# A change to a kernel

A Trainium2 kernel in raw Bass. Each change is traced through the code before it is run; then its result is given, and at the end why.

## The inputs

From the reference program:

~~~python
D_MODEL = 1024
BATCH = 1
SEQ = 512
DEPTH = 1
HEAD_DIM = 64
BRANCH_WIDTH = 8 * HEAD_DIM
RWKV_HEADS = BRANCH_WIDTH // HEAD_DIM
RWKV_WIDTH = BRANCH_WIDTH
RWKV_W_LORA = 64
RWKV_A_LORA = 64
RWKV_G_LORA = 128
RWKV_LN_EPS = 64e-5
NSA_HEADS = BRANCH_WIDTH // HEAD_DIM
NSA_KV_GROUPS = 2
NSA_WIDTH = BRANCH_WIDTH
NSA_KV_WIDTH = NSA_KV_GROUPS * HEAD_DIM
CMP_STRIDE = 16
CMP_LEN = 2 * CMP_STRIDE
CMP_HIDDEN = 256
SEL_BLOCK = 64
SEL_TOPK = 16
SEL_OVERLAP_W = (1.0, 2.0, 2.0, 2.0, 1.0)
SEL_FORCE_SCORE = 1e4
NSA_WINDOW = 512
Q_BLOCK = 128
SWA_HEADS = BRANCH_WIDTH // HEAD_DIM
SWA_KV_HEADS = 2
SWA_WIDTH = BRANCH_WIDTH
SWA_KV_WIDTH = SWA_KV_HEADS * HEAD_DIM
SWA_WINDOW = 128
REL_BUCKETS = 32
REL_MAX_DIST = 1024
FFN_HIDDEN = ((8 * D_MODEL + 3 * 256 - 1) // (3 * 256)) * 256
N_BRANCHES = 3
NORM_EPS = 1e-6
NEG_INF = -1e30
RWKV_COLS = 3 * RWKV_WIDTH + RWKV_W_LORA + RWKV_A_LORA + RWKV_G_LORA
NSA_COLS = NSA_WIDTH + 6 * NSA_KV_WIDTH + 3 * NSA_HEADS
~~~

The reference program's inputs, by name, type and shape:

~~~text
x: float32 [1, 512, 1024]
norm_pre_mix: float32 [1, 1024]
norm_post_mix: float32 [1, 1024]
norm_pre_ffn: float32 [1, 1024]
norm_post_ffn: float32 [1, 1024]
w_in: float32 [1, 1024, 6936]
rwkv_mu: float32 [1, 1792]
rwkv_w0: float32 [1, 512]
rwkv_w2: float32 [1, 64, 512]
rwkv_a0: float32 [1, 512]
rwkv_a2: float32 [1, 64, 512]
rwkv_g2: float32 [1, 128, 512]
rwkv_k_k: float32 [1, 512]
rwkv_k_a: float32 [1, 512]
rwkv_r_k: float32 [1, 8, 64]
rwkv_ln_w: float32 [1, 512]
rwkv_ln_b: float32 [1, 512]
nsa_pe_k: float32 [1, 32, 64]
nsa_pe_v: float32 [1, 32, 64]
nsa_ck_w1: float32 [1, 2048, 256]
nsa_ck_w2: float32 [1, 256, 64]
nsa_cv_w1: float32 [1, 2048, 256]
nsa_cv_w2: float32 [1, 256, 64]
swa_sinks: float32 [1, 8]
rel_bias: float32 [32, 16]
w_branch: float32 [1, 3, 512, 1024]
w_out: float32 [1, 1024, 1024]
ffn_w_gate: float32 [1, 1024, 2816]
ffn_w_up: float32 [1, 1024, 2816]
ffn_w_down: float32 [1, 2816, 1024]
~~~

## The kernel

This version passes the check below. Parts that the changes do not touch are left out, as marked.

~~~python
import numpy as np
import concourse.bass as bass
from concourse import mybir
F32 = mybir.dt.float32
F32R = mybir.dt.float32r
ALU = mybir.AluOpType
ACT = mybir.ActivationFunctionType
AX = mybir.AxisListType
T, D, P = 512, 1024, 128
HD, NH = 64, 8
BW = NH * HD
KC = D // P
# ... lines 13 to 17 left out
NCMP = T // 16 - 1
WIN = 128
C = 64
CH = 256
NEG = -1e30
EPS, LN_EPS = 1e-6, 64e-5
BUCKET0 = list(range(16)) + [16, 21, 27, 35, 46, 59, 77, 99, 128, 166, 216, 280, 363, 470]
PAR = {}
_row = 0
for _name, _n in (("g_pre_mix", 8), ("g_post_mix", 8), ("g_pre_ffn", 8), ("g_post_ffn", 8), ("mu", 14), ("w0", 4),
# ... lines 28 to 41 left out
def constants():
    con = np.zeros((P, NCON + 4 * P), np.float32)
    s, t = np.arange(P)[:, None], np.arange(P)[None, :]
    put = lambda name, x: con.__setitem__((slice(None), slice(CON[name], CON[name] + x.shape[1])), x)
# ... lines 46 to 66 left out
JOBS = []
# ... lines 68 to 72 left out
NS0 = len(JOBS)
AT = {job[:3]: n for n, job in enumerate(JOBS)}
for _n in (0, 1, 2, 3, 6, 7, 8, 9, 10):
    JOBS.append(("nsa", _n, 0, 8))
NSA_LAST = len(JOBS) - 1
SW0 = len(JOBS)
for _n in range(6):
    JOBS.append(("swa", _n, 0, 8))
GS = 3
_gates = [("gate", _i, 0, 8) for _i in list(range(3 * GS, 3 * KC)) + list(range(3 * GS))]
JOBS += _gates[:3 * (KC - GS)]
GC0 = len(JOBS)
JOBS += _gates[3 * (KC - GS):]
MERGE0 = len(JOBS)
for _d in range(KC):
    for _b in range(3):
        JOBS.append(("branch", 3 * _d + _b, 0, 4))
OUT0 = len(JOBS)
for _n in range(KC):
    JOBS.append(("out", _n, 0, 8))
FF0 = len(JOBS)
for _f in range(NF):
    JOBS.append(("ffg", _f, 0, 8))
    JOBS.append(("ffu", _f, 0, 8))
DN0 = len(JOBS)
ND = NF
for _n in range(ND):
# ... lines 100 to 106 stand in the diff
HOME = {OUT0 + 2: NSPL, OUT0 + 3: NSPL + 1, OUT0 + 4: NSPL + 2, OUT0 + 5: NSPL + 3, FF0: NSPL, FF0 + 1: NSPL + 1,
        DN0 + 18: NSPL + 4, DN0 + 19: NSPL + 5}
FREE = {OUT0 + 2: OUT0, OUT0 + 3: OUT0, OUT0 + 4: OUT0, OUT0 + 5: OUT0, OUT0 + 6: OUT0 + 1, OUT0 + 7: OUT0 + 2,
        FF0: OUT0 + 3, FF0 + 1: OUT0 + 4, FF0 + 2: FF0, FF0 + 3: FF0,
        DN0 + 18: DN0, DN0 + 19: DN0, DN0 + 20: DN0 + 17, DN0 + 21: DN0 + 18}
def is_cmp(n):
    return JOBS[n][0] == "cmp"
def group_of(n):
    return sum(not is_cmp(m) for m in range(n))
DENSE = [n for n in range(NJ) if not is_cmp(n)]
CMPS = [n for n in range(NJ) if is_cmp(n)]
def slot_of(n):
    return NSPL + 6 if is_cmp(n) else HOME.get(n, group_of(n) % NSPL)
def slot_free(n):
    if is_cmp(n):
        return CMPS[CMPS.index(n) - 1] + 1 if n > CMPS[0] else 0
    g = group_of(n)
    return FREE.get(n, DENSE[g - NSPL] + 1 if g >= NSPL else 0)
def width_of(n):
    return 8 if is_cmp(n) else JOBS[n][3]
def loaded_value(n):
    return 16 * sum(LOADS[m] for m in range(n % NRAW, n + 1, NRAW))
FILL = []
PT_UP = len(FILL); FILL += [4, 4, 8, 8, 20]
PT_CP = []
# ... lines 132 to 134 left out
STEPS = []
# ... lines 136 to 147 left out
_ends = np.cumsum([j[3] for j in JOBS[NS0:MERGE0]])
# ... lines 149 to 152 left out
for _f in FILL:
    _k += _f
    DONE.append(NS0 + int(np.sum(_ends <= _k)))
assert DONE[-1] == MERGE0
FILLED = np.cumsum(FILL)
ATT_JOB = NS0 + int(np.sum(_ends - 8 < FILLED[PT_ATT - 1] + 8))
assert all(j[3] == 8 for j in JOBS[ATT_JOB - 1:MERGE0])
# ... lines 160 to 167 left out
def build(nc, x, w_in, w_branch, w_out, w_gate, w_up, w_down, w2, a2, g2, ck1, ck2, cv1, cv2, sinks, rel_bias,
          par1, par2, con, hot, out):
    base = 16512
    class Region:
        def __init__(self, at):
            self.at = at
        def take(self, name, shape, dt=F32):
            n = (4 * int(np.prod(shape[1:])) + 31) // 32 * 32
            t = nc.alloc_sbuf_tensor_at(name, list(shape), dt, offset=self.at)
# ... lines 177 to 186 left out
    WHI = per.take("WHI", [P, NSPL, 8, P], F32R)
    WLO = per.take("WLO", [P, NSPL, 8, P], F32R)
    HHI = per.take("HHI", [P, KC, T], F32R)
    HLO = per.take("HLO", [P, KC, T], F32R)
# ... lines 191 to 217 left out
    XTOK0 = at("XTOK0", 76, [P, 4, D])
# ... lines 219 to 251 left out
    MHI = at("MHI", 0, [P, KC, T], F32R)
    MLO = at("MLO", 72, [P, KC, T], F32R)
# ... lines 254 to 275 left out
    OMU = MISC[:, 80:94]
    NSNK = MISC[:, 72:80]
    FSS, FSTD, FBIAS, FRINV = (MISC[:, a:b] for a, b in ((46, 54), (54, 58), (58, 62), (62, 66)))
    OSS, OSTD, OBIAS, ORINV, XSS, XRINV = (MISC[:, a:b] for a, b in (
        (18, 26), (26, 30), (30, 34), (34, 38), (38, 42), (42, 46)))
    DIAG = SSUM[:, :].rearrange("p (t n) -> p t n", t=4)
    assert Z + 132.9 * KB <= 229344, (Z + 132.9 * KB)
    ident, bones, ones = CONP[:, 0:128], CONP[:, 128:256], CONP[:, 256:384]
    def mask(name, n=128):
        c = CON[name] - NCONP
        return MASK[:, c:c + n]
    def par(name, i):
        return PARC[:, PAR[name] + i:PAR[name] + i + 1]
    bias_rows = nc.dram_tensor("bias_rows", (8, 1024), F32, kind="Internal").ap()
    spilled = nc.dram_tensor("spilled", (len(SPILLED), P, T), F32, kind="Internal").ap()
    def stage(n):
        e = SPILLED.index(n)
        return SQ[:, e % NSTAGE, :]
    psum = [nc.alloc_psum_tensor(f"ps{n}", [P, T], F32) for n in range(8)]
    DB, R = psum[0:2], psum[2:8]
    DB4 = [DB[0], DB[1], R[0], R[1]]
    def head_cols(n, jj, sink=0):
        w = keys_of(n) + sink
        return slice(w * jj, w * jj + w)
    def out_bank(t, dh):
# ... lines 301 to 306 stand in the diff
        s = slot_of(n)
        if s < NSPL:
            return WHI[:, s, :, :], WLO[:, s, :, :]
        if s < NSPL + 4:
            return XWHI[:, s - NSPL, :, :], XWLO[:, s - NSPL, :, :]
        if s < NSPL + 6:
            return YWHI[:, s - NSPL - 4, :, :], YWLO[:, s - NSPL - 4, :, :]
        return CHI[:, :, :], CLO[:, :, :]
    sem = lambda name: nc.alloc_semaphore(name)
    con_in, x_in, par_in, wsmall_in, hot_in = sem("con_in"), [sem(f"x_in{t}") for t in range(4)], sem("par_in"), sem("wsmall_in"), sem("hot_in")
    tb_in, tbs_in, g2_in, cw2_in, rows_out = sem("tb_in"), sem("tbs_in"), sem("g2_in"), sem("cw2_in"), sem("rows_out")
    w_loaded = [sem(f"w_loaded{s}") for s in range(NRAW)]
    spill_out = [sem(f"spill_out{e}") for e in range(NSTAGE)]
    swq_in, gates_in = sem("swq_in"), [sem(f"gates_in{s}") for s in range(2)]
    w_hi, w_lo, dense_done, dense_evac = sem("w_hi"), sem("w_lo"), sem("dense_done"), sem("dense_evac")
    prow_T, prow_ok, rel_mm, rel_ok, rel_tbl = sem("prow_T"), sem("prow_ok"), sem("rel_mm"), sem("rel_ok"), sem("rel_tbl")
    rel_in = sem("rel_in")
    xT_done, xsq_ok, xlo_ok, xsum_ok = sem("xT_done"), sem("xsq_ok"), sem("xlo_ok"), sem("xsum_ok")
    xhigh_ok = sem("xhigh_ok")
    norm_ss, norm_std, norm_rinv = sem("norm_ss"), sem("norm_std"), sem("norm_rinv")
    mixed_ok, tanh_ok, eps_ok = sem("mixed_ok"), sem("tanh_ok"), sem("eps_ok")
    zmm_done, sig_ok = sem("zmm_done"), sem("sig_ok")
    kk_raw, kk_sq, kk_ss, kk_rinv, kk_bc, kk_ok = (sem(s) for s in (
        "kk_raw", "kk_sq", "kk_ss", "kk_rinv", "kk_bc", "kk_ok"))
    selt_in, selt_ok = sem("selt_in"), sem("selt_ok")
# ... lines 332 to 358 left out
    def job_sources(n):
        kind, i, part, _ = JOBS[n]
        every, full = slice(0, P), slice(0, {"cmp": CH, "out": T, "down": T}.get(kind, P))
        if kind in ("nsa", "swa") and i < 4:
            c = (NSA0 if kind == "nsa" else SWA0) + HD * i
            return [(every, slice(0, HD), chunked(w_in, c, HD)), (every, slice(HD, P), chunked(w_in, c + 4 * HD, HD))]
# ... lines 365 to 376 left out
        if kind == "branch":
            heads = w_branch[i % 3].rearrange("(g j d) n -> g d j n", g=2, d=HD)
            return [(slice(HD * g, HD * g + HD), full, heads[g][:, :, P * (i // 3):P * (i // 3) + P]) for g in range(2)]
# ... lines 380 to 386 left out
    def spilled_before(eng, n):
        jobs = [m for m in SPILLED if m < n]
        for s in spill_out:
            mine = [m for m in jobs if spill_sem(m) is s]
            if mine:
                eng.wait_ge(s, 16 * len(mine))
    def raw_of(n):
        slot = WRAW[:, n % NRAW, 0:width_of(n), :]
        wide = {"cmp": CH, "out": T, "down": T}.get(JOBS[n][0])
        return slot.rearrange("p k n -> p (k n)").rearrange("p (k n) -> p k n", n=wide) if wide else slot
    class Chain:
        def __init__(self, eng, name):
            self.eng, self.sem, self.n = eng, nc.alloc_semaphore(name), 0
        def do(self, ins):
            self.n += 1
            ins.then_inc(self.sem, 1)
        def link(self, ins):
            self.do(ins)
            self.eng.wait_ge(self.sem, self.n)
        def settle(self):
            self.eng.wait_ge(self.sem, self.n)
    selt = con[0:64, CON["selT"]:CON["selT"] + 4 * P].rearrange("h (m p) -> h m p", m=4)
    block = nc.Block()
    with block:
        @block.sync
# ... lines 412 to 422 stand in the diff
                    sp.dma_start(MASK[:, :], con[:, NCONP:NCON]).then_inc(hot_in, 16)
                if n == 3:
                    sp.dma_start(SELT[0][:, :, :], selt).then_inc(selt_in, 16)
                    sp.dma_start(WA[0:64, :], w2).then_inc(wsmall_in, 16)
                    sp.dma_start(WA[64:128, :], a2).then_inc(wsmall_in, 16)
                if n - 4 in SPILLED:
                    sp.wait_ge(dense_evac, group_of(n - 4) + 1)
                    sp.dma_start(spilled[SPILLED.index(n - 4)], stage(n - 4)).then_inc(spill_sem(n - 4), 16)
                if n == ATT_JOB + 3:
                    sp.wait_ge(gn_ok, 4)
                    spilled_before(sp, SW0 + 6)
                    sp.dma_start(SWQ[:, :, :], spilled[0:6].rearrange("b p t -> p b t")).then_inc(swq_in, 16)
                for d in range(GS, KC):
                    if n == MERGE0 + max(1, 3 * (d - 2)):
                        sp.wait_ge(pv_mm, NSA_STEPS)
                        if d >= 5:
                            sp.wait_ge(mt_ok, d - 4)
                        spilled_before(sp, GC0)
                        at0, e0 = 3 * d % 15, 6 + 3 * (d - GS)
                        sp.dma_start(GATES[:, at0:at0 + 3, :], spilled[e0:e0 + 3].rearrange("b p t -> p b t"))\
                            .then_inc(gates_in[(d - GS) % 2], 16)
                if n >= NRAW:
                    sp.wait_ge(w_lo, n - NRAW + 1)
                for part, cols, src in job_sources(n):
                    sp.dma_start(raw_of(n)[part, :, cols], src).then_inc(w_loaded[n % NRAW], 16)
            sp.wait_ge(dense_done, OUT0)
# ... lines 449 to 451 left out
            with sp.Fori(0, NF // 2) as i:
                for u in range(4):
                    n = FF0 + u
                    sp.wait_ge(w_lo, i * 4 + (n - NRAW + 1))
# ... lines 456 to 459 left out
            for n in range(DN0, NJ):
                sp.wait_ge(w_lo, n - NRAW + 1)
                for part, cols, src in job_sources(n):
                    sp.dma_start(raw_of(n)[part, :, cols], src).then_inc(w_loaded[n % NRAW], 16)
            for t in range(4):
                for dh in range(2):
                    sp.wait_ge((fin_pool, fin_dve)[dh], t + 1)
                    cols = slice(T * dh, T * dh + T)
                    sp.dma_start(out.rearrange("(t p) d -> p t d", p=P)[:, t, cols], OTOK[:, t, cols])\
# ... lines 469 to 471 left out
        def _(pool):
# ... lines 473 to 475 left out
            def lo_part(n, chunks):
                hi, lo = split_of(n)
                return pool.tensor_tensor(lo[:, 0:chunks, :], WRAW[:, n % NRAW, 0:chunks, :],
                                          hi[:, 0:chunks, :].bitcast(F32), ALU.subtract)
            def hi_part(n, k0, k1):
                return pool.tensor_copy(WHI[:, slot_of(n), k0:k1, :], WRAW[:, n % NRAW, k0:k1, :])
            def whole_tile(n):
                if n in POOL_HI:
                    pool.wait_ge(w_loaded[n % NRAW], loaded_value(n))
                    pool.wait_ge(dense_done, slot_free(n))
                    hi_part(n, 0, width_of(n)).then_inc(w_hi, 1)
                pool.wait_ge(w_hi, n + 1)
                lo_part(n, width_of(n)).then_inc(w_lo, 1)
            for n in range(ATT_JOB):
                whole_tile(n)
            split = {"at": int(_ends[ATT_JOB - NS0 - 1]), "pieces": 0}
            def split_upto(count):
                while split["at"] < min(count, int(_ends[-1])):
                    n = NS0 + int(np.sum(_ends <= split["at"]))
                    k = 8 - (int(_ends[n - NS0]) - split["at"])
                    if k == 0:
                        pool.wait_ge(w_loaded[n % NRAW], loaded_value(n))
                        pool.wait_ge(dense_done, slot_free(n))
                    hi = hi_part(n, k, k + 2)
# ... lines 500 to 503 left out
                    else:
                        hi.then_inc(w_hi, 1)
                        pool.wait_ge(w_hi, n + 1)
                    lo = pool.tensor_tensor(WLO[:, slot_of(n), k:k + 2, :], WRAW[:, n % NRAW, k:k + 2, :],
                                            WHI[:, slot_of(n), k:k + 2, :].bitcast(F32), ALU.subtract)
                    if k == 6:
                        lo.then_inc(w_lo, 1)
# ... lines 511 to 515 left out
            def weigh(n):
# ... lines 517 to 523 left out
                for g in range(2):
                    for jj in range(len(j)):
                        u = len(j) * g + jj
                        at0 = head_cols(n, jj, kind == "swa").start
                        e, rd = EB[:, n % 3, g, at0:at0 + keys_of(n)], STAT[:, n % 4, 2, u:u + 1]
# ... lines 529 to 545 left out
            for n in range(MERGE0, FF0):
                whole_tile(n)
            for u in range(4):
                if u == 2:
                    pool.wait_ge(xtok_in, 16)
                    for n in range(8):
                        t, cols = n // 2, slice(T * (n % 2), T * (n % 2) + T)
                        pool.wait_ge(ox_ok, n + 1)
                        pool.tensor_tensor(X1TOK[:, t, cols], OX[:, t % 2, cols], XTOK[:, t, cols], ALU.add).then_inc(x1_ok, 1)
                pool.wait_ge(w_hi, FF0 + u + 1)
                lo_part(FF0 + u, 8).then_inc(w_lo, 1)
            with pool.Fori(0, NF // 2 - 1) as i:
                for u in range(4, 8):
                    pool.wait_ge(w_hi, i * 4 + (FF0 + u + 1))
                    lo_part(FF0 + u, 8).then_inc(w_lo, 1)
            for n in range(DN0, NJ):
                pool.wait_ge(w_hi, n + 1)
                lo_part(n, 8).then_inc(w_lo, 1)
            for t in range(4):
                pool.wait_ge(dn_ox, 2 * t + 1)
                pool.tensor_tensor(OTOK[:, t, 0:T], OTOK[:, t, 0:T], X1TOK[:, t, 0:T], ALU.add).then_inc(fin_pool, 1)
        @block.scalar
        def _(act):
            act.dma_start(CONP[:, :], con[:, 0:NCONP]).then_inc(con_in, 16)
            act.dma_start(PRAW[0:NPAR1, 0, :], par1).then_inc(par_in, 16)
            act.dma_start(PRAW[0:NPAR2, 1, :], par2).then_inc(par_in, 16)
            act.wait_ge(eps_ok, 1)
            act.activation(MISC[:, 70:72], EPSC, ACT.Sqrt)
            def hi_part(n):
# ... lines 575 to 581 stand in the diff
            def x_square(t):
                act.wait_ge(x_in[t], 16)
# ... lines 584 to 596 stand in the diff
            def x_high(kv):
                act.wait_ge(xf_ok, 4 * kv + 4)
                act.activation(XHI[kv][:, :, :], XF[kv][:, :, :], ACT.Copy).then_inc(xhi_ok, 1)
            for n in range(2, NS0):
                hi_part(n)
                if n == 5:
                    act.wait_ge(rel_ok, 1)
                    act.dma_start(bias_rows, VR[:, :]).then_inc(rows_out, 16)
                if n == AT["rwkv", 4, 0]:
                    x_high(0)
                if n == AT["rwkv", 5, 0]:
                    act.wait_ge(selt_in, 16)
                    act.activation(SELR[0][:, :, :], SELT[0][:, :, :], ACT.Copy).then_inc(selt_ok, 1)
                if n == AT["rwkv", 7, 0]:
                    x_high(1)
                if n == AT["rwkv", 9, 0]:
                    for m in range(4):
                        act.wait_ge(kk_raw, m + 1)
                        act.activation(TMP[:, m, :], KK[:, m, :], ACT.Square).then_inc(kk_sq, 1)
                if n == AT["rwkv", 10, 0]:
                    act.wait_ge(kk_ss, 1)
                    act.activation(HROOT[0], R[5][0:32, :], ACT.Sqrt).then_inc(norm_std, 1)
            act.wait_ge(mixed_ok, 13)
            act.activation(RW[0:64, 12, :], RW[0:64, 12, :], ACT.Tanh).then_inc(tanh_ok, 1)
            act.wait_ge(rows_out, 16)
            for m in range(4):
                hi_part(NS0 + m)
                act.wait_ge(zmm_done, m + 1)
                act.activation(CUM[:, m, :], R[(2 * m) % 4][:, :], ACT.Sigmoid, bias=par("w0", m)).then_inc(sig_ok, 1)
                act.activation(AA[:, m, :], R[(2 * m + 1) % 4][:, :], ACT.Sigmoid, bias=par("a0", m)).then_inc(sig_ok, 1)
# ... lines 627 to 630 left out
            def chunk_exps(cp):
                at0 = slice(cp * P, (cp + 1) * P)
                act.activation(E1[:, :, :], CUM[:, :, at0], ACT.Exp).then_inc(exp_ok, 1)
                act.activation(E2[:, :, :], CUM[:, :, at0], ACT.Exp, scale=-1.0).then_inc(exp_ok, 1)
            act.wait_ge(cum_ok, 4)
            chunk_exps(0)
            for cp in range(4):
# ... lines 638 to 645 left out
                for lv in range(1, 6):
                    for c in range(2):
                        slots = slice(4 * c, 4 * c + 4)
# ... lines 649 to 678 left out
            act.activation(HROOT[1], R[0][0:32, :], ACT.Sqrt, scale=1.0 / HD, bias=EPSC[0:32, 1:2]).then_inc(norm_std, 1)
# ... lines 680 to 684 left out
            act.activation(HT[:, :, :], HT[:, :, :], ACT.Tanh, scale=0.7978845608028654).then_inc(hg_t, 1)
            for m in range(4):
                act.wait_ge(gn_n, m + 1)
                act.activation(TMP[:, m, :], TMP[:, m, :], ACT.Identity, scale=par("ln_w", m),
                               bias=par("ln_b", m)).then_inc(gn_aff, 1)
# ... lines 690 to 697 left out
            def exps(n):
# ... lines 699 to 707 left out
                for g in range(2):
                    act.wait_ge(sc_ok, 2 * n + g + 1)
                    for jj in range(len(j)):
                        u, cols = len(j) * g + jj, head_cols(n, jj, kind == "swa")
                        last = act.activation(EB[:, n % 3, g, cols], EB[:, n % 3, g, cols], ACT.Exp, scale=-1.0,
# ... lines 713 to 736 left out
            hi_part(MERGE0)
            hi_part(MERGE0 + 1)
            act.wait_ge(dense_evac, group_of(MERGE0 - 1) + 1)
            n = MERGE0 + 2
            for d in range(KC):
                if d >= GS:
                    act.wait_ge(gates_in[(d - GS) % 2], 16 * ((d - GS) // 2 + 1))
                for b in range(3):
                    i = 3 * d % 15 + b
                    act.activation(GATES[:, i, :], GATES[:, i, :], ACT.Sigmoid).then_inc(gsig_ok, 1)
                    hi_part(n)
# ... lines 748 to 751 left out
            for n in range(OUT0 + 2, FF0):
                hi_part(n)
            act.wait_ge(dense_done, OUT0 + 4)
# ... lines 755 to 758 left out
            hi_part(FF0)
            hi_part(FF0 + 1)
            def out_stats(t):
                if t < 3:
                    act.wait_ge(out_t, t + 1)
                else:
                    act.wait_ge(dense_done, FF0)
# ... lines 766 to 769 left out
                act.activation(OSTD[:, t:t + 1], OSS[:, 4 + t:5 + t], ACT.Sqrt, scale=1.0 / D,
# ... lines 771 to 775 left out
            def h2_high(h):
                act.wait_ge(x1T, 2 * h + 2)
                for k in range(KC):
                    act.activation(HHI[:, k, 256 * h:256 * h + 256], x1_block(h, k), ACT.Identity,
                                   scale=par("g_pre_ffn", k)).then_inc(h2hi_ok, 1)
# ... lines 781 to 791 left out
            act.activation(XRINV, XSS, ACT.Sqrt, scale=1.0 / D, bias=EPSC[:, 0:1]).then_inc(norm_std, 1)
            hi_part(FF0 + 2)
            hi_part(FF0 + 3)
            def hi_loop(n, i, chunks):
                act.wait_ge(w_loaded[n % NRAW], i * 16 + loaded_value(n))
                act.wait_ge(dense_done, i * 4 + (n - NSPL + 1))
                act.activation(WHI[:, n % NSPL, 0:chunks, :], WRAW[:, n % NRAW, 0:chunks, :],
                               ACT.Copy).then_inc(w_hi, 1)
# ... lines 800 to 820 left out
            hi_part(DN0)
            ffn_act(1, i)
            for n in range(DN0 + 1, NJ):
                if n == DN0 + 18:
                    act.wait_ge(ff_lo, NF)
                hi_part(n)
                if n == DN0 + 13:
                    act.wait_ge(dense_done, DN0 + 11)
# ... lines 829 to 833 left out
            for t in range(4):
# ... lines 835 to 840 left out
                act.activation(FSTD[:, t:t + 1], FSS[:, 4 + t:5 + t], ACT.Sqrt, scale=1.0 / D,
                               bias=FBIAS[:, t:t + 1]).then_inc(dn_std, 1)
        @block.vector
        def _(dve):
# ... lines 845 to 847 left out
            def evac_rinv(n, dst):
                dve.wait_ge(dense_done, n + 1)
                return dve.tensor_tensor(dst, DB[group_of(n) % 2][:, :], RINV[:, :], ALU.mult)
            def evac(n):
# ... lines 852 to 855 left out
                if kind in ("nsa", "swa") and i < 4:
                    dst = NQ[:, i, :] if kind == "nsa" else stage(n)
                    dve.wait_ge(dense_done, n + 1)
                    ins = dve.scalar_tensor_tensor(out=dst, in0=DB[group_of(n) % 2][:, :], scalar=HD ** -0.5,
# ... lines 860 to 875 left out
                                              op0=ALU.add, op1=ALU.mult))
                dve.tensor_scalar(HG[:, :, :], HG[:, :, :], 0.5, None, ALU.mult).then_inc(hg_ok, 1)
            def compress_in(kv):
                dve.wait_ge(dense_evac, group_of(AT["nsa", 4 + kv, 0]) + 1)
                pe = PARC[:, PAR["pe"] + 32 * kv:PAR["pe"] + 32 * kv + 32].rearrange("p (j l) -> p j l", l=2)
                for l in range(2):
                    for g in range(2):
                        p = slice(64 * g, 64 * g + 64)
                        src = NQ[p, 4 + kv, :]
                        v = bass.AP(src.tensor, src.offset + l, [list(src.ap[0]), [2, 16], [16, NCMP]])
                        dve.tensor_tensor(XF[kv][64 * l:64 * l + 64, :, g * NCMP:(g + 1) * NCMP], v,
                                          pe[p, :, l:l + 1].broadcast_to([64, 16, NCMP]), ALU.add).then_inc(xf_ok, 1)
            def compress_low(kv):
                dve.wait_ge(xhi_ok, kv + 1)
                dve.tensor_tensor(XLO[kv][:, :, :], XF[kv][:, :, :], XHI[kv][:, :, :].bitcast(F32), ALU.subtract)\
                   .then_inc(xsplit_ok, 1)
            def evacs(point):
                while NS0 + state["evac"] < DONE[point]:
                    n = NS0 + state["evac"]
                    evac(n)
                    state["evac"] += 1
            dve.memset(EPSC[:, 0:1], EPS)
            dve.memset(EPSC[:, 1:2], LN_EPS).then_inc(eps_ok, 1)
            dve.wait_ge(con_in, 16)
            def x_square(t):
# ... lines 901 to 915 stand in the diff
            link(dve.reciprocal(XRINV, XRINV))
            for t in range(4):
                dve.tensor_scalar(DIAG[:, t, :], ident, XRINV[:, t:t + 1], None, ALU.mult).then_inc(diag_ok, 1)
            dve.wait_ge(norm_ss, 1)
            link(dve.tensor_copy(RINV[:, :], R[4][:, :]))
            dve.wait_ge(prow_T, 1)
            link(dve.memset(PSH[:, :, 0:1], 0.0))
            link(dve.tensor_scalar(OMU, PARC[:, PAR["mu"]:PAR["mu"] + 14], -1.0, 1.0, ALU.mult, ALU.add))
            def mixed(n, i):
                bank, cur = DB[group_of(n) % 2], PSH[:, i % 2, 1:T + 1]
                dve.wait_ge(dense_done, n + 1)
                do(dve.scalar_tensor_tensor(out=RW[:, i, :], in0=bank[:, :], scalar=OMU[:, i:i + 1], in1=RINV[:, :],
                                            op0=ALU.mult, op1=ALU.mult))
                dve.tensor_tensor(cur, bank[:, :], RINV[:, :], ALU.mult).then_inc(dense_evac, 1)
                chain.settle()
                dve.wait_ge(dense_evac, group_of(n) + 1)
                dve.scalar_tensor_tensor(out=RW[:, i, :], in0=PSH[:, i % 2, 0:T], scalar=par("mu", i), in1=RW[:, i, :],
                                         op0=ALU.mult, op1=ALU.add).then_inc(mixed_ok, 1)
            def inverse_split(v):
                hi, lo = HINV[v][0:32, :], HINV[v][32:64, :]
                link(dve.reciprocal(HROOT[v], HROOT[v]))
                link(dve.tensor_copy(hi, HROOT[v]))
                return dve.tensor_tensor(lo, HROOT[v], hi.bitcast(F32), ALU.subtract)
            for n in range(NS0):
                kind, i, part, _ = JOBS[n]
# ... lines 941 to 956 left out
                if i == 7:
                    dve.wait_ge(mixed_ok, 8)
                    for m in range(4):
                        dve.tensor_scalar(KK[:, m, :], RW[:, 4 + m, :], par("k_k", m), None, ALU.mult).then_inc(kk_raw, 1)
# ... lines 961 to 970 left out
            dve.wait_ge(dense_done, CMPS[-1] + 1)
            dve.tensor_copy(HG[:, :, :], R[4][0:2 * NCMP, :].rearrange("p (k n) -> p k n", k=2)).then_inc(cmp_read, 1)
            dve.wait_ge(hot_in, 48)
            for m in range(4):
# ... lines 975 to 979 left out
                do(dve.tensor_scalar(DSH[:, :], AA[:, m, :], 1.0, par("k_a", m), ALU.subtract, ALU.mult))
# ... lines 981 to 991 left out
            def scaled_bk(cp):
                at0 = slice(cp * P, (cp + 1) * P)
# ... lines 994 to 996 left out
                do(dve.tensor_tensor(BK[:, :, :, 0:C], two(AA[:, :, at0]), two(E2[:, :, :]), ALU.mult))
                do(dve.tensor_tensor(BK[:, :, :, C:P], two(RW[:, 4:8, at0]), two(E2[:, :, :]), ALU.mult))
# ... lines 999 to 1002 left out
            for cp in range(4):
                pt = PT_CP[cp]
                s = slice(cp * P, (cp + 1) * P)
# ... lines 1006 to 1077 left out
            for m in range(4):
                dve.scalar_tensor_tensor(out=CUM[:, m, :], in0=RW[:, m, :], scalar=par("r_k", m), in1=RW[:, 4 + m, :],
# ... lines 1080 to 1131 left out
            def bias_of(tiles, h, at0, n, step=1):
                full = tiles[:, h, :]
                return bass.AP(full.tensor, full.offset + at0, [list(full.ap[0]), [-step, n]])
            def scores(n):
# ... lines 1136 to 1139 left out
                if kind == "cmp":
# ... lines 1141 to 1143 left out
                    for g in range(2):
                        full = TB[:, 4 * g, :]
                        rel = bass.AP(full.tensor, full.offset + P * (i + 1) - 32, [list(full.ap[0]), [T, 4], [-16, nc_]])
# ... lines 1147 to 1156 left out
                    dve.tensor_tensor(e, e, CMAX.unsqueeze(2).broadcast_to([P, NH, nc_]), ALU.subtract).then_inc(sc_ok, 2)
                    return
                w, tiles = keys_of(n), TB if kind == "nsa" else TBS
                for g in range(2):
                    for jj in range(len(j)):
                        h, u, at0 = j[jj] + 4 * g, len(j) * g + jj, head_cols(n, jj, kind == "swa").start
                        first = 3e38 if kind == "nsa" else NSNK[:, h:h + 1]
                        last = dve.tensor_tensor_reduce(EB[:, n % 3, g, at0:at0 + w], R[g][:, head_cols(n, jj)],
# ... lines 1165 to 1194 left out
            def split_o(b, m):
                dve.wait_ge(ohi_ok, 4 * b + m + 1)
                dve.tensor_tensor(OLO[:, b, m, :], O[:, b, m, :], OHI[:, b, m, :].bitcast(F32), ALU.subtract)\
# ... lines 1198 to 1204 left out
            n = MERGE0
            for d in range(KC):
                gates = GATES[:, 3 * d % 15:3 * d % 15 + 3, :]
                for b in range(3):
                    dve.wait_ge(gsig_ok, 3 * d + b + 1)
                    dve.wait_ge(dense_done, n + 1)
                    if b == 0:
                        if d >= 2:
                            dve.wait_ge(mhi_ok, d - 1)
                        ins = dve.tensor_tensor(MT[:, d % 2, :], DB[group_of(n) % 2][:, :], gates[:, 0, :], ALU.mult)
                    else:
                        ins = dve.tensor_tensor(DSH2[:, b - 1, :], DB[group_of(n) % 2][:, :], gates[:, b, :], ALU.mult)
# ... lines 1217 to 1226 left out
                dve.tensor_tensor(MLO[:, d, :], MT[:, d % 2, :], MHI[:, d, :].bitcast(F32), ALU.subtract).then_inc(mlo_ok, 1)
            dve.wait_ge(mlo_ok, KC)
# ... lines 1229 to 1231 left out
            def x_out(t):
                dve.wait_ge(o_std, t + 1)
                link(dve.reciprocal(ORINV[:, t:t + 1], OSTD[:, t:t + 1]))
                for dh in range(2):
                    if t >= 2:
                        dve.wait_ge(x1_ok, 2 * (t - 2) + dh + 1)
                    cols = slice(T * dh, T * dh + T)
                    dve.scalar_tensor_tensor(out=OX[:, t % 2, cols], in0=out_bank(t, dh)[:, :], scalar=ORINV[:, t:t + 1],
                                             in1=GPM[:, cols], op0=ALU.mult, op1=ALU.mult).then_inc(ox_ok, 1)
            def h2_low(h):
                for k in range(KC):
                    dve.wait_ge(h2hi_ok, 8 * h + 2 * (k // 2) + 2)
                    cols = slice(256 * h, 256 * h + 256)
                    dve.scalar_tensor_tensor(out=HLO[:, k, cols], in0=x1_block(h, k), scalar=par("g_pre_ffn", k),
                                             in1=HHI[:, k, cols].bitcast(F32), op0=ALU.mult, op1=ALU.subtract).then_inc(h2lo_ok, 1)
# ... lines 1247 to 1259 left out
            with dve.Fori(0, NF // 2) as i:
                for f in range(2):
                    b = 3 * f
                    dve.wait_ge(dense_done, i * 4 + (FF0 + 2 * f + 1))
# ... lines 1264 to 1270 left out
                    dve.wait_ge(dense_done, i * 4 + (FF0 + 2 * f + 2))
                    dve.tensor_tensor(FT[:, b + 2, :], FT[:, b, :], DB4[2 * f + 1][:, :], ALU.mult).then_inc(ff_hid, 1)
                    dve.wait_ge(ff_hi, i * 2 + (f + 1))
                    dve.tensor_tensor(DLO[:, bass.ds(i * 2 + f, 1), :], FT[:, b + 2, :],
                                      DHI[:, bass.ds(i * 2 + f, 1), :].bitcast(F32), ALU.subtract).then_inc(ff_lo, 1)
# ... lines 1276 to 1279 left out
            for t in range(4):
                dve.wait_ge(dn_std, t + 1)
                link(dve.reciprocal(FRINV[:, t:t + 1], FSTD[:, t:t + 1]))
                for dh in range(2):
                    cols = slice(T * dh, T * dh + T)
                    dve.scalar_tensor_tensor(out=OTOK[:, t, cols], in0=down_bank(t, dh)[:, :], scalar=FRINV[:, t:t + 1],
                                             in1=GPF[:, cols], op0=ALU.mult, op1=ALU.mult).then_inc(dn_ox, 1)
# ... lines 1287 to 1289 left out
        def _(pe):
            dense = {"n": 0, "k": 0}
            def rhs(n, k):
# ... lines 1293 to 1296 left out
                if kind == "branch":
                    return OHI[:, i % 3, k, :], OLO[:, i % 3, k, :]
                return HHI[:, k, :], HLO[:, k, :]
            def product(dst, n, k, hi, lo, start, stop):
                s = group_of(n) % NSPL
                pe.matmul(dst, WHI[:, s, k, :], hi, start=start, stop=False)
                pe.matmul(dst, WHI[:, s, k, :], lo, start=False, stop=False)
                return pe.matmul(dst, WLO[:, s, k, :], hi, start=False, stop=stop)
            def cmp_product(n, k, hi, lo, start, stop):
                kv = JOBS[n][1]
                dst, cols = R[4][0:2 * NCMP, CH * kv:CH * kv + CH], slice(2 * k, 2 * k + 2)
                whi, wlo = (w[:, cols, :].rearrange("p k n -> p (k n)") for w in split_of(n))
                pe.matmul(dst, hi, whi, start=start, stop=False)
                pe.matmul(dst, lo, whi, start=False, stop=False)
                return pe.matmul(dst, hi, wlo, start=False, stop=stop)
            def steps(count):
                for _ in range(count):
                    n, k = dense["n"], dense["k"]
                    kind, i, part, chunks = JOBS[n]
                    g = group_of(n)
                    if k == 0:
                        pe.wait_ge(w_lo, n + 1)
                        if g >= 2 and kind != "cmp":
                            pe.wait_ge(dense_evac, g - 1)
                        if kind == "cmp":
# ... lines 1322 to 1329 stand in the diff
                    else:
                        last = product(DB[g % 2][:, :], n, k, hi, lo, k == 0, k == chunks - 1)
                    dense["k"] += 1
# ... lines 1333 to 1338 stand in the diff
                steps(sum(j[3] for j in JOBS[dense["n"]:n]))
# ... lines 1340 to 1362 stand in the diff
            steps(4)
            pe.wait_ge(hot_in, 48)
            pe.wait_ge(rel_in, 16)
            pe.matmul(R[0][0:8, :], TBL[:, 0:8], HOT[:, 0:512], start=True, stop=True)
            pe.matmul(R[1][0:8, 0:128], TBL[:, 0:8], HOT[:, 512:640], start=True, stop=True)
            pe.matmul(R[2][0:8, 0:384], TBL[:, 8:16], HOT[:, 640:1024], start=True, stop=True).then_inc(rel_mm, 1)
            upto(AT["rwkv", 9, 0] + 1)
            for m in range(4):
                pe.wait_ge(kk_sq, m + 1)
                last = pe.matmul(R[5][0:32, :], mask("sel")[:, 32 * m:32 * m + 32], TMP[:, m, :], start=m == 0, stop=m == 3)
            last.then_inc(kk_ss, 1)
            upto(AT["rwkv", 11, 0] + 1)
            pe.wait_ge(kk_rinv, 1)
            pe.wait_ge(selt_ok, 1)
            for m in range(4):
                last = pe.matmul(R[m][:, :], SELR[0][:, m, :], HINV[0][:, :], start=True, stop=True)
            last.then_inc(kk_bc, 1)
            upto(NS0)
            pe.wait_ge(wsmall_in, 32)
            pe.wait_ge(tanh_ok, 1)
            pe.wait_ge(kk_ok, 4)
            for m in range(4):
                if m >= 2:
                    pe.wait_ge(sig_ok, 2 * m - 2)
                pe.matmul(R[(2 * m) % 4][:, :], WA[0:64, m * P:(m + 1) * P], RW[0:64, 12, :], start=True, stop=True)
# ... lines 1388 to 1392 left out
            def values_T(cp):
                flat = RW[:, :, :].rearrange("p a t -> p (a t)")
                for c in range(2):
                    for m in range(4):
                        at0 = (8 + m) * T + cp * P + c * C - C
                        last = tr(R[c][:, m * P:(m + 1) * P], flat[:, at0:at0 + P])
# ... lines 1399 to 1401 left out
            half = [slice(0, 64), slice(64, 128)]
            for cp in range(4):
# ... lines 1404 to 1428 left out
                for lv in range(1, 6):
# ... lines 1430 to 1446 left out
                    if lv == 4:
                        pe.wait_ge(bkend_ok, cp + 1)
                        pe.wait_ge(g_ok, 4 * cp + 4)
                        for c in range(2):
                            for m in range(4):
                                last = tr(R[4 + c][:, m * P:(m + 1) * P], BK[:, m, c, :])
# ... lines 1453 to 1540 left out
            for b in range(2):
                for t in range(4):
                    last = tr(R[2 + b][:, t * P:(t + 1) * P], NQ[:, 7 + 2 * b, t * P:(t + 1) * P])
# ... lines 1544 to 1547 left out
            for i in range(4):
                last = tr(R[1][:, 64 * i:64 * i + 2 * NCMP], HG[:, i // 2, P * (i % 2):P * (i % 2) + P], 2 * NCMP)
# ... lines 1550 to 1564 left out
            def qk(n):
# ... lines 1566 to 1575 left out
                if kind == "cmp":
# ... lines 1577 to 1581 left out
                    if i == 3:
                        pe.wait_ge(swq_in, 16)
                        for t in range(4):
                            last = tr(R[t // 2][:, P * (1 + t % 2):P * (2 + t % 2)], SWQ[:, 5, t * P:(t + 1) * P])
                last.then_inc(qk_mm, 1)
            def p_transpose(n):
# ... lines 1588 to 1591 left out
                for g in range(2):
                    if STEPS[n][0] == "cmp":
                        last = tr(R[2 + g][:, 0:P], ECB[:, g, :, :].rearrange("p j c -> p (j c)"))
                        continue
                    for jj in range(len(STEPS[n][2])):
                        at0, to = (head_cols(n, jj, s).start for s in (STEPS[n][0] == "swa", 0))
                        for k in range(keys_of(n) // P):
                            last = tr(R[2 + g][:, to + k * P:to + k * P + P], EB[:, n % 3, g, at0 + k * P:at0 + k * P + P])
# ... lines 1600 to 1636 left out
            assert dense["n"] == MERGE0
            steps(sum(j[3] for j in JOBS[MERGE0:OUT0]))
            def out_product(dst, j, kk, t, start, stop):
                k, cols = 2 * (j % 4) + kk, slice(t * P, (t + 1) * P)
                whi, wlo = (w.rearrange("p k n -> p (k n)")[:, T * kk:T * kk + T] for w in split_of(OUT0 + j))
                pe.matmul(dst, MHI[:, k, cols], whi, start=start, stop=False)
                pe.matmul(dst, MLO[:, k, cols], whi, start=False, stop=False)
                return pe.matmul(dst, MHI[:, k, cols], wlo, start=False, stop=stop)
            def x1_transposes(t):
                for k in range(KC):
                    last = tr(x1_block(t // 2, k)[:, P * (t % 2):P * (t % 2) + P], X1TOK[:, t, k * P:(k + 1) * P])
                last.then_inc(x1T, 1)
            for j in range(4):
                pe.wait_ge(w_lo, OUT0 + j + 1)
# ... lines 1651 to 1654 left out
                last.then_inc(dense_done, 1)
            pe.wait_ge(dense_evac, group_of(OUT0))
            for t in range(4):
                for j in range(4, 8):
                    if t == 0:
                        pe.wait_ge(w_lo, OUT0 + j + 1)
# ... lines 1661 to 1668 left out
                else:
                    last.then_inc(dense_done, 4)
            def first_half_tile(u, h):
                hi, lo = split_of(FF0 + u)
                cols = slice(256 * h, 256 * h + 256)
                for k in range(KC):
                    if u == 0 and h:
                        pe.wait_ge(h2lo_ok, 8 + k + 1)
                    pe.matmul(DB4[u][:, cols], hi[:, k, :], HHI[:, k, cols], start=k == 0, stop=False)
                    pe.matmul(DB4[u][:, cols], hi[:, k, :], HLO[:, k, cols], start=False, stop=False)
                    last = pe.matmul(DB4[u][:, cols], lo[:, k, :], HHI[:, k, cols], start=False, stop=k == KC - 1)
                return last
            def ffn_tile(i, f, u):
                n = FF0 + 2 * f + u
                pe.wait_ge(w_lo, i * 4 + (n + 1))
                for k in range(8):
                    last = product(DB4[2 * f + u][:, :], n, k, HHI[:, k, :], HLO[:, k, :], k == 0, k == 7)
                last.then_inc(dense_done, 1)
            pe.wait_ge(h2lo_ok, 8)
            for u in range(2):
                pe.wait_ge(w_lo, FF0 + u + 1)
# ... lines 1690 to 1694 left out
            first_half_tile(0, 1).then_inc(dense_done, 1)
            first_half_tile(1, 1).then_inc(dense_done, 1)
# ... lines 1697 to 1705 left out
            def down_product(t, j, kk, start, stop):
                k, cols, dst = 2 * (j % 11) + kk, slice(t * P, (t + 1) * P), down_bank(t, j // 11)[:, :]
                whi, wlo = (w.rearrange("p k n -> p (k n)")[:, T * kk:T * kk + T] for w in split_of(DN0 + j))
                pe.matmul(dst, DHI[:, k, cols], whi, start=start, stop=False)
                pe.matmul(dst, DLO[:, k, cols], whi, start=False, stop=False)
                return pe.matmul(dst, DHI[:, k, cols], wlo, start=False, stop=stop)
            for j in range(18):
                pe.wait_ge(w_lo, DN0 + j + 1)
# ... lines 1714 to 1718 left out
                last.then_inc(dense_done, 1)
            for t in range(4):
                for j in range(18, ND):
                    if t == 0:
                        pe.wait_ge(w_lo, DN0 + j + 1)
# ... lines 1724 to 1751 left out
~~~

## The check

Each version is built for the chip and then run in the instruction-level simulator with its race detector on. The run must end, and the outputs must be finite and agree with the reference within bounds. A version can fail by a data race, a semaphore race, a deadlock, NaN or inf, wrong values, a read of memory that it has not written, or a refusal by the build. The simulator fills memory that was never written with NaN and refuses most reads of bytes that still belong to an earlier tile. The race detector takes semaphore waits and drains, with what follows from them, as order. Queue order serves between TensorE's matmuls and transposes, except in the row-tile case below; on another engine it does not order a compute instruction's write after an earlier compute instruction's read, whatever the distance. It also counts as data races, when nothing orders them, two engines on one PSUM bank and 32-partition quadrant, reads included; two matmuls from different row tiles of one tiling mode into one bank and quadrant; and two Pool instructions in which different Q7 cores both read or both write the same 16 partitions, the cores being counted from each operand's start partition. A wait on an engine's compute instruction covers its earlier compute instructions. Most reads of SBUF or PSUM bytes last written under another tensor's name are refused, padding included.

## Change 1, to the kernel above

~~~diff
--- before.py
+++ after.py
@@ -100,7 +100,7 @@
     JOBS.append(("down", _n, 0, 8))
 NJ = len(JOBS)
 NRAW, NSPL = 4, 2
-POOL_HI = [1] + list(range(NS0 + 4, MERGE0))
+POOL_HI = [0] + list(range(NS0 + 4, MERGE0))
 SPILLED = list(range(SW0, GC0))
 NSTAGE = 2
 LOADS = [2 if (j[0] in ("nsa", "swa") and j[1] < 4) or (j[0] == "branch" and j[1] % 3) else 1 for j in JOBS]
@@ -301,6 +301,8 @@
         return psum[(2, 3, 4, 5, 0, 1, 6, 7)[4 * dh + t]]
     def down_bank(t, dh):
         return psum[4 + t if dh == 0 else t]
+    def x_block(h, k):
+        return psum[4 * h + k // 2][:, 256 * (k % 2):256 * (k % 2) + 256]
     def x1_block(h, k):
         return psum[(2, 3, 0, 1, 2, 3, 4, 6)[4 * h + k // 2]][:, 256 * (k % 2):256 * (k % 2) + 256]
     def split_of(n):
@@ -412,11 +414,9 @@
         def _(sp):
             def x_tile(t):
                 sp.dma_start(XTOK0[:, t, :], x[t * P:(t + 1) * P, :]).then_inc(x_in[t], 16)
-            for t in range(3):
+            for t in range(4):
                 x_tile(t)
             for n in range(FF0):
-                if n == 1:
-                    x_tile(3)
                 if n == 2:
                     sp.dma_start(HOT[:, :], hot).then_inc(hot_in, 16)
                     sp.dma_start(SNK, bass.AP(sinks.tensor, 0, [[0, P], [1, NH]])).then_inc(hot_in, 16)
@@ -575,7 +575,7 @@
                 act.wait_ge(w_loaded[n % NRAW], loaded_value(n))
                 if slot_free(n):
                     act.wait_ge(dense_done, slot_free(n))
-                if n in (2, MERGE0):
+                if n in (1, MERGE0):
                     act.wait_ge(w_hi, n)
                 act.activation(split_of(n)[0][:, 0:width_of(n), :], WRAW[:, n % NRAW, 0:width_of(n), :],
                                ACT.Copy).then_inc(w_hi, 1)
@@ -584,13 +584,15 @@
                 act.activation(SQ[:, :, :].rearrange("p a t -> p (a t)"), XTOK0[:, t, :], ACT.Square,
                                accum_out=XSS[:, t:t + 1]).then_inc(xsq_ok, 1)
             x_square(0)
+            act.wait_ge(prow_ok, 2)
+            for h in range(2):
+                for k in range(KC):
+                    act.wait_ge(xT_done, 4 * h + k // 2 + 1)
+                    act.activation(HHI[:, k, 256 * h:256 * h + 256], x_block(h, k), ACT.Identity,
+                                   scale=par("g_pre_mix", k)).then_inc(xhigh_ok, 1)
+            hi_part(1)
             act.wait_ge(xsq_ok, 1)
             x_square(2)
-            hi_part(0)
-            act.wait_ge(prow_ok, 2)
-            for k in range(KC):
-                act.wait_ge(xT_done, k + 1)
-                act.activation(HHI[:, k, :], psum[k][:, :], ACT.Identity, scale=par("g_pre_mix", k)).then_inc(xhigh_ok, 1)
             act.wait_ge(xsq_ok, 2)
             act.wait_ge(xsum_ok, 2)
             act.activation(XRINV, XSS, ACT.Sqrt, scale=1.0 / D, bias=EPSC[:, 0:1]).then_inc(norm_std, 1)
@@ -901,15 +903,17 @@
                 dve.wait_ge(x_in[t], 16)
                 dve.tensor_tensor_reduce(TMP[:, 0:2, :].rearrange("p a t -> p (a t)"), XTOK0[:, t, :], XTOK0[:, t, :],
                                          1.0, 0.0, ALU.mult, ALU.add, XSS[:, t:t + 1]).then_inc(xsum_ok, 1)
-            x_square(1)
             dve.wait_ge(prow_T, 1)
             dve.tensor_copy(PARC[:, 0:NPAR1], R[5][:, 0:NPAR1]).then_inc(prow_ok, 1)
             dve.tensor_copy(PARC[:, NPAR1:NPAR1 + NPAR2], R[5][:, P:P + NPAR2]).then_inc(prow_ok, 1)
+            x_square(1)
             dve.wait_ge(prow_ok, 2)
-            for k in range(KC):
-                dve.wait_ge(xhigh_ok, k + 1)
-                dve.scalar_tensor_tensor(out=HLO[:, k, :], in0=psum[k][:, :], scalar=par("g_pre_mix", k),
-                                         in1=HHI[:, k, :].bitcast(F32), op0=ALU.mult, op1=ALU.subtract).then_inc(xlo_ok, 1)
+            for h in range(2):
+                for k in range(KC):
+                    cols = slice(256 * h, 256 * h + 256)
+                    dve.wait_ge(xhigh_ok, 8 * h + 2 * (k // 2) + 2)
+                    dve.scalar_tensor_tensor(out=HLO[:, k, cols], in0=x_block(h, k), scalar=par("g_pre_mix", k),
+                                             in1=HHI[:, k, cols].bitcast(F32), op0=ALU.mult, op1=ALU.subtract).then_inc(xlo_ok, 1)
             dve.wait_ge(xsum_ok, 1)
             x_square(3)
             dve.wait_ge(norm_std, 1)
@@ -1322,8 +1326,6 @@
                             pe.wait_ge(xsplit_ok, i + 1)
                         if kind == "branch":
                             pe.wait_ge(olo_ok, 4 * (i % 3) + 4)
-                    if n == 0:
-                        pe.wait_ge(xlo_ok, k + 1)
                     hi, lo = rhs(n, k)
                     if kind == "cmp":
                         last = cmp_product(n, k, hi, lo, part == 0 and k == 0, part == 3 and k == 3)
@@ -1333,6 +1335,17 @@
                     if k == chunks - 1:
                         last.then_inc(dense_done, 1)
                         dense["n"], dense["k"] = n + 1, 0
+            def first_tile():
+                pe.wait_ge(w_hi, 1)
+                for k in range(KC):
+                    pe.wait_ge(xlo_ok, KC + k + 1)
+                    pe.matmul(DB[0][:, :], WHI[:, 0, k, :], HHI[:, k, :], start=k == 0, stop=False)
+                    pe.matmul(DB[0][:, :], WHI[:, 0, k, :], HLO[:, k, :], start=False, stop=False)
+                pe.wait_ge(w_lo, 1)
+                for k in range(KC):
+                    last = pe.matmul(DB[0][:, :], WLO[:, 0, k, :], HHI[:, k, :], start=False, stop=k == KC - 1)
+                last.then_inc(dense_done, 1)
+                dense["n"] = 1
             def fill(point):
                 steps(FILL[point])
             def upto(n):
@@ -1340,23 +1353,22 @@
             def tr(dst, src, n=P):
                 return pe.transpose(dst, src, ident[0:n, 0:n])
             pe.wait_ge(con_in, 16)
-            def x_transpose(t, k):
-                return tr(psum[k][:, t * P:(t + 1) * P], XTOK0[:, t, k * P:(k + 1) * P])
-            for t in range(3):
+            def x_transposes(t):
                 pe.wait_ge(x_in[t], 16)
-                for k in range(KC - 1):
-                    x_transpose(t, k)
+                for k in range(KC):
+                    at0 = P * (t % 2)
+                    last = tr(x_block(t // 2, k)[:, at0:at0 + P], XTOK0[:, t, k * P:(k + 1) * P])
+                    if t % 2 and k % 2:
+                        last.then_inc(xT_done, 1)
+            x_transposes(0)
             pe.wait_ge(par_in, 32)
             tr(R[5][:, 0:NPAR1], PRAW[0:NPAR1, 0, :], NPAR1)
             tr(R[5][:, P:P + NPAR2], PRAW[0:NPAR2, 1, :], NPAR2).then_inc(prow_T, 1)
-            pe.wait_ge(x_in[3], 16)
-            for k in range(KC - 1):
-                x_transpose(3, k).then_inc(xT_done, 1)
+            x_transposes(1)
             pe.wait_ge(prow_ok, 2)
-            for t in range(4):
-                last = x_transpose(t, KC - 1)
-            last.then_inc(xT_done, 1)
-            steps(8)
+            x_transposes(2)
+            x_transposes(3)
+            first_tile()
             steps(4)
             pe.wait_ge(diag_ok, 4)
             pe.matmul(R[4][:, :], ones, SSUM[:, :], start=True, stop=True).then_inc(norm_ss, 1)
~~~

### Trace

1. Diff, in order.
 - `POOL_HI` swaps job 1 for job 0. This touches `w_hi` and `WHI` slots 0 and 1.
 - `x_block(h, k)` is new: bank `4h + k//2`, 256 columns.
 - SP issues all four `x_tile` loads first.
 - `hi_part` in ACT waits on `w_hi` for n in (1, MERGE0).
 - ACT: `x_square(0)`, 16 half-width writes of `HHI`, `hi_part(1)`, then `x_square(2)`.
 - DVE: the parameter copies move before `x_square(1)`, and `HLO` is written as 16 halves.
 - PE: the `n == 0` wait on `xlo_ok` goes, `first_tile` is added, and the transposes are regrouped by half.

2. Who increments `w_hi` first? Pool runs `whole_tile(0)`: it waits `w_loaded[0]`, waits `dense_done` 0 (`slot_free(0)` is 0), then `hi_part(0,...)` brings `w_hi` to 1. ACT's `hi_part(1)` now has `if n in (1, MERGE0): act.wait_ge(w_hi, n)`, so it starts with `w_hi` at 1 and brings it to 2. ACT's n=2 needs no wait, since ACT itself made increment 2 and increment 3 follows on the same engine. Pool's next increment is for NS0+4, and `whole_tile(NS0+3)` has by then waited `w_hi >= NS0+4`. Every value has one possible author.

3. Are the raw and split buffers of jobs 0 and 1 still guarded? `lo_part(0)` follows Pool's own wait on `w_hi` 1, which also orders the eight Q7 cores. `lo_part(1)` waits `w_hi` 2 from ACT. SP reloads `WRAW` slot 0 for job 4 only at `w_lo` 1, after Pool's copy and subtract. Job 2 overwrites `WHI` slot 0 only after `slot_free(2) = 1`, that is `dense_done` 1, incremented by the last matmul of `first_tile`.

4. Do the transposes fill every block? t=0 writes columns 0:128 of `x_block(0,k)`, t=1 writes 128:256. Banks run 0,0,1,1,2,2,3,3. With `t % 2 and k % 2`, t=1 increments `xT_done` at k=1,3,5,7, giving 1 to 4, each when its bank is finished. t=3 gives 5 to 8 for banks 4 to 7. ACT waits `4h + k//2 + 1`: (0,0) waits 1, (0,7) waits 4, (1,0) waits 5, (1,7) waits 8. The PSUM page says matmuls complete in program order, so the t=0 or t=2 writes are covered as well.

5. Can PE meet a reader in a bank? While t=1 is written, PE may be in bank 1 when ACT reads bank 0, which are different banks. Bank 7 is `R[5]`, with the two parameter transposes. DVE reads it after `prow_T` 1, while PE is at most in banks 0 to 3. PE then waits `prow_ok` 2 before `x_transposes(2)`, whose k=6,7 write bank 7. That suspicion closes.

6. Can ACT and DVE meet in a bank? DVE waits `xhigh_ok >= 8h + 2*(k//2) + 2`. For (0,0) it is 2: both ACT reads of bank 0 are over. For (0,5) it is 6, bank 2. For (1,0) it is 10, for (1,7) it is 16. ACT is always past the bank that DVE opens, and the same wait shows the `HHI` halves as written. ACT and DVE write disjoint column halves of their own buffers, and `par` was read-ready for both through `prow_ok` 2.

7. Is `first_tile` early on data or on bank 0? It waits `w_hi` 1 for `WHI` slot 0. At k=0 `xlo_ok` 9 means the eight half-0 subtractions plus (1,0) are done, so bank 0 has no reader left: DVE's are finished and ACT's precede them. Both halves of `HHI[:,0,:]` and `HLO[:,0,:]` exist. At k=3 it needs 12, at k=7 it needs 16, reachable since 2*8 = 16. DVE at (1,k) had waited for at least the ACT write of (1,k). `w_lo` 1 guards `WLO` before the third products.

8. Are the flags and sums right? `start=k == 0` stands only on the first matmul with `WHI` and `HHI`, clearing the bank's bits that the transposes set. The other 23 matmuls have start False, and stop stands on the last `WLO` product. The same three products per k are summed in another order. `dense["n"] = 1` with k at 0 leaves job 1 ready, and the two following `steps(4)` finish it in `DB[1]`, bank 1, free after `xlo_ok` 16. `dense_done` 1 is incremented once. `R[4]`, bank 6, is written by the norm matmul afterwards, also past 16.

9. Does a cycle arise? ACT's first parameter wait needs DVE, which needs `prow_T`, which needs PE after `x_in[0]`, `con_in` and `par_in`; ACT has issued those two loads beforehand. Then PE finishes all transposes without ACT. ACT's `hi_part(1)` needs only Pool's first copy. DVE needs `xhigh_ok` 16, all before `hi_part(1)` in ACT. DVE's `x_square(3)` follows, giving `xsum_ok` 2 for the ACT root. `w_lo` 1 needs only Pool. No cycle is formed.

10. What of the statistics? ACT's second square still waits `xsq_ok` 1 before rewriting `SQ`; DVE's waits `xsum_ok` 1 before rewriting `TMP`. The ACT root waits both at 2. `PARC` is written by DVE before `x_square(1)`, in disjoint ranges. `w_lo` 1 no longer implies ACT's squares are finished; on printed lines it gates a reload of `WRAW`, and `XTOK0` readers are ordered before `dense_done` 1 (PE) and `norm_std` 1 (ACT), which DVE waits for. Region neighbours in lines 177 to 275 and the opening Pool lines 473 to 475 are left out. SP's `HOT` and `SNK` loads were not gated by the squares earlier either.

11. Weighing: the riskiest new access is `first_tile` writing bank 0 while half-0 blocks were read from it. `pe.wait_ge(xlo_ok, KC + k + 1)`, 9 on the first trip, closes it together with DVE's wait on `xhigh_ok`. The shared increments of `w_hi` are closed by the n=1 wait. No fault was found on the printed lines; the forecast is a pass, with the omitted layout lines as the remaining doubt.

Verdict before the run: it passes the check (chance of passing: 88 in 100).

### Result

The version passed the check. It also gave the right result on a Trainium2 chip.

## Why change 1 passed

A near version failed with a data race:

~~~text
PsumBankConflict: PSUM bank conflict (core 0): DVE READ(ps0) and the earlier Activation READ(ps0) both use PSUM bank 0, partitions 0-31, and nothing orders them: the earlier instruction is Activation instruction #7 and engine DVE is only synchronized with Activation instructions through #6.
Prior Instruction I-1230 : ACT Activation wait:S[xT_done]>=1 out=[dt.float32r@HHI_58_set+512:[[4096, 128], [1, 256]]] in=[dt.float32@ps0_set+256:[[512, 128], [1, 256]], 0, dt.float32@PARC_50_set+1:[[138, 128], [1, 1]], 0] func=ActivationFunctionType.Identity  update:S[xhigh_ok]++1
[cut]
~~~

From that version to this one:

~~~diff
--- before.py
+++ after.py
@@ -912,5 +912,5 @@
                 for k in range(KC):
                     cols = slice(256 * h, 256 * h + 256)
-                    dve.wait_ge(xhigh_ok, 8 * h + k + 1)
+                    dve.wait_ge(xhigh_ok, 8 * h + 2 * (k // 2) + 2)
                     dve.scalar_tensor_tensor(out=HLO[:, k, cols], in0=x_block(h, k), scalar=par("g_pre_mix", k),
                                              in1=HHI[:, k, cols].bitcast(F32), op0=ALU.mult, op1=ALU.subtract).then_inc(xlo_ok, 1)
~~~

The easiest place to break is the new packing of two blocks in one bank. `x_block(h, k)` puts k and k+1 of an even k in bank `4 * h + k // 2`, and both ACT (for `HHI`) and DVE (for `HLO`) read it. The deciding rule, stated by the check and shown by the message, is that two engines on one PSUM bank and quadrant must be ordered, reads included. The PSUM skill page says the same of the hardware.

The near version waited `8 * h + k + 1`. For (0,0) that is 1, which covers only ACT's read of block (0,0). ACT's next read, `ps0_set+256`, is block (0,1) in the same bank, and the message reports DVE synchronised only through ACT instruction #6 while #7 reads `ps0`.

The passing line waits `8 * h + 2 * (k // 2) + 2`: 2 for (0,0), 10 for (1,0), 16 for (1,7). ACT has then finished both reads of the bank. In the old kernel each k had its own bank, so `k + 1` was enough.

Besides `pe.wait_ge(prow_ok, 2)`, which keeps PE out of bank 7 until DVE has read the parameters, two further lines guard PE against the readers. `xT_done` rises only at `t % 2 and k % 2`, after PE's last transpose into a bank. `first_tile` waits for `xlo_ok` of at least 9 before it writes bank 0.

The trace in hindsight. Step 6 decided it: it tested ACT against DVE in one bank and found the waits 2, 6, 10 and 16, which recount correctly. Steps 4, 5 and 7 close the PE side.

Step 9 is false twice. "ACT's `hi_part(1)` needs only Pool's first copy": it also waits `w_loaded[1]`, an SP load. "`w_lo` 1 needs only Pool": Pool first waits `w_loaded[0]`, also an SP load. SP issues both loads without a wait on ACT, so no cycle arises.

Step 10 left the region layout and the opening Pool lines open; the pass reports no fault there. Step 8 relied on job 1 having eight chunks, which stands in left-out lines.

To carry over. When a change packs two blocks that two engines read into one PSUM bank and quadrant, check that the second engine's read is ordered with each of the first engine's accesses to the whole bank, not only with that to the block it consumes; here its wait covers both of the first engine's reads.
